# A change to a kernel

A Trainium2 kernel in raw Bass. Each change is traced through the code before it is run; then its result is given, and at the end why.

## The inputs

From the reference program:

~~~python
D_MODEL = 1024
BATCH = 1
SEQ = 1024
DEPTH = 1
DEC_BATCH = 8
DEC_SEQ = 16
PAST_LEN = 1024
CHUNK = 64
GMLP_CHUNK = 128
GMLP_WIDTH = D_MODEL // 2
GMLP_HEADS = 4
GMLP_HEAD_DIM = GMLP_WIDTH // GMLP_HEADS
SSM_WIDTH = D_MODEL - GMLP_WIDTH
SSM_GROUP = 16
SSM_GROUPS = SSM_WIDTH // SSM_GROUP
SSM_STATE = 64
MIX_WIDTH = GMLP_WIDTH + SSM_WIDTH
IN_WIDTH = 2 * GMLP_WIDTH + SSM_WIDTH
N_EXPERTS = 16
N_EXPERT_GROUPS = 4
EXPERTS_PER_GROUP = N_EXPERTS // N_EXPERT_GROUPS
TOP_K = 2
D_EXPERT = D_MODEL // 2
EPS = 1e-6
DT_MIN = 1e-3
DT_MAX = 1e-1
kernel_name = 'hybrid_gmlp_s5_moe_stream_step'
F32 = jnp.float32
~~~

The reference program's inputs, by name, type and shape:

~~~text
x_prompt: float32 [1, 1024, 1024]
x_sample: float32 [8, 16, 1024]
c_prompt: float32 [1, 1024]
c_sample: float32 [8, 1024]
state_s5_re: float32 [1, 8, 32, 64]
state_s5_im: float32 [1, 8, 32, 64]
w_ada: float32 [1, 1024, 6144]
b_ada: float32 [1, 6144]
g_norm_mix: float32 [1, 1024]
g_norm_ffn: float32 [1, 1024]
w_in: float32 [1, 1024, 1536]
gmlp_v_gain: float32 [1, 512]
gmlp_w_spatial: float32 [1, 4, 128, 128]
gmlp_b_spatial: float32 [1, 4, 128]
s5_a_re: float32 [1, 32, 64]
s5_a_im: float32 [1, 32, 64]
s5_log_dt: float32 [1, 32]
s5_b_re: float32 [1, 32, 64, 16]
s5_b_im: float32 [1, 32, 64, 16]
s5_c_re: float32 [1, 32, 16, 64]
s5_c_im: float32 [1, 32, 16, 64]
s5_d: float32 [1, 32, 16]
s5_w_glu: float32 [1, 512, 512]
s5_b_glu: float32 [1, 512]
w_out: float32 [1, 1024, 1024]
w_router: float32 [1024, 16]
b_router: float32 [16]
w_gate: float32 [1, 16, 1024, 512]
w_up: float32 [1, 16, 1024, 512]
w_down: float32 [1, 16, 512, 1024]
g_final: float32 [1024]
~~~

## The kernel

This version passes the check below. Parts that the changes do not touch are left out, as marked.

~~~python
import math
from contextlib import ExitStack
import concourse.bass as bass
from concourse import mybir
ALU = mybir.AluOpType
ACT = mybir.ActivationFunctionType
AX = mybir.AxisListType
F32 = mybir.dt.float32
I32 = mybir.dt.int32
BF16 = mybir.dt.bfloat16
F32R = mybir.dt.float32r
P = 128
D = 1024
KD = D // P
SEQ, DB, DS = 1024, 8, 16
NT = (SEQ + DB * DS) // P
TP = SEQ // P
TOK = NT * P
NC = 1 + DB
GW = D // 2
GH = 4
KG = GW // P
SG, SQ, SS = 32, 16, 64
PR = SG // 2
L = 8
CH = TOK // L
CP = SEQ // L
SB = 2
NE, NG, EG = 16, 4, 4
DE = D // 2
KE = DE // P
BN = 192
HB = BN // 2
CAP = TOK
ROUNDS = CAP // BN
EXTRA = 2 * TOK // (BN + 1)
MAXB = NE + EXTRA
LROWS = (MAXB + 1) * BN
SLOTS, SLW = 2 * KE + KE, D
EPS = 1e-6
PI = math.pi
TWO_PI_HI = 6.28125
TWO_PI_MID = 0.0019340515136718750
TWO_PI_LO = 2 * math.pi - TWO_PI_HI - TWO_PI_MID
assert CAP % BN == 0 and L * SQ == P
def hybrid_step(nc, x_prompt, x_sample, c_prompt, c_sample, state_re, state_im, w_ada, b_ada, g_mix, g_ffn,
# ... lines 47 to 50 left out
    with ctx:
        def sb(name, shape, dt=F32):
            return ctx.enter_context(nc.sbuf_tensor(name, shape, dt))
        def sem(name):
            return ctx.enter_context(nc.semaphore(name))
        ctx.enter_context(nc.allow_non_contiguous_dma(reason="small parameter tables"))
        ub_d = nc.dram_tensor("ub_scratch", (GW, L, CH), F32).ap()
        y_d = nc.dram_tensor("y_scratch", (GW, L, CH), F32).ap()
        h2_d = nc.dram_tensor("h2_scratch", (TOK, D), F32).ap()
        list_d = nc.dram_tensor("list_scratch", (LROWS, 1), I32).ap()
        ys_d = nc.dram_tensor("expert_rows", (MAXB * BN, D), F32).ap()
# ... lines 62 to 69 left out
        def area(region, start, *shape, parts=P):
            n = math.prod(shape)
            a = off[region] + start
            flat = arena[0:parts, a:a + n]
            if len(shape) == 1:
                return flat
            names = ["i", "j", "k", "l"][:len(shape)]
            return flat.rearrange("p (" + " ".join(names) + ") -> p " + " ".join(names),
                                  **dict(zip(names[1:], shape[1:])))
        ring = area("RW", 0, 3, KD, 512)
        hT = area("RA", 0, KD, TOK)
        H = area("RA", 0, 2, PR, CH)
        Y = area("RA", 4608, SG, CH)
        dtmp = area("RC", 0, SG, SQ)
        uT = area("RB", 0, KG, TOK)
        vn = area("RC", 0, NT, GW)
        bT = area("RC", 0, KG, TOK)
        ubT = area("RD", 0, 2, L, CH)
        U = area("RE", 0, SG, CH)
        yT = area("RE", 0, KG, L * CH)
        W = area("RF", 0, 2, PR, L + 1, SQ)
        X1 = area("RE", 0, NT, D)
        MT = area("RG", 0, SG, P)
# ... lines 93 to 96 left out
        crow = area("RB", 768, 4, P)
        wsrow = area("RB", 1280, GH, P)
        junk_x = area("RB", 2304, 512).bitcast(BF16)
        junk_h = area("RA", 5120, 512).bitcast(BF16)
        zi = area("RB", 2816, LROWS // P).bitcast(I32)
        zf = area("RT", 2048, 512)
        vgain = area("RD", 1536, GW)
        bsp = area("RD", 512, GH, P)
        smp = area("RT", 1024, 6, PR, DB)
        cc = area("RT", 2048, 2, PR, SQ)
        arows = area("RD", 1024, 512, parts=NC)
        EH = area("RT", 512, 2, PR, SS)
# ... lines 109 to 112 left out
        KT = area("RE", 0, SG, P, parts=SQ)
# ... lines 114 to 117 left out
        gfb = area("RD", 0, 2, D)
# ... lines 119 to 125 left out
        XR = area("RB", 0, 2, D, parts=HB)
        OUT = area("RB", 2048, 2, D, parts=HB)
# ... lines 128 to 131 left out
        def rounded(name, region, start, *shape, dt=F32R):
            return nc.alloc_sbuf_tensor_at(name, [P, *shape], dt, offset=arena_at + 4 * (off[region] + start))
# ... lines 134 to 136 left out
                for n in range(SLOTS)]
        x_hl = rounded("x_hl", "RC", 0, KD, 2, BN)
        he_hl = rounded("he_hl", "RT", 0, 2, KE, HB + P)
        SLICE_ORDER = [("gate", 0), ("up", 0), ("gate", 1), ("up", 1), ("gate", 2), ("up", 2), ("gate", 3), ("up", 3)] \
            + [("down", f) for f in range(KE)]
        YA = area("RW", 0, 4, 2, D)
        fin = area("RW", 8192, 2, D)
        gfin = area("RG", 0, D)
        rt = area("RC", 0, 16, NT * NE)
        ident = sb("ident", [P, P])
        tri = sb("tri", [P, P], BF16)
        ones = sb("ones", [P, P], BF16)
        modT = sb("modT", [P, 48, NC])
# ... lines 150 to 154 left out
        LP = sb("LP", [P, 2, PR, L + 1])
        LR = sb("LR", [P, 2, PR, L])
# ... lines 157 to 181 left out
        B = [ctx.enter_context(nc.psum_tensor(f"bank{i}", [P, 512], F32)) for i in range(8)]
        names = ("ys_zero idx_seen wide_in ws_zero ld_gain ld_vec ld_s5 ld_c ld_mlp ld_x0 ld_x1 ld_x2 ld_x3 ld_w0 ld_w1 ld_w2 ld_xres ld_gates "
                 "consts zeroed cols_t cond_t s5_t ws_t cond_done cT_done w_table kt_ps kt_sb kt_done mt_placed "
                 "ada_rows ada_ps ada_sb am_done sq_done x_rs x_norm x_used xt_ps ht_sb_v ht_sb_s ring_used ub_ps ub_sb ub_out0 ub_out1 u_in "
                 "v_ps v_gelu v_done v_out uu_ps u_sb e_done g_nat g_ps g_sb v5_ps v5_used h_done ws_done "
                 "mix_ps mix_sb y_ps y_sb y_out y_in glu_ps sig_sb b_done bc_ps bc_sb wo_ps wo_used x1_done ss_done rs_done "
                 "h2_rows h2_out0 h2_out1 h2t_ps h2t_sb lg_ps exp_done e_in oh_done pre_ps pos_done list_zero scat tab_done "
                 "idx_in rows_in xt2_ps xt2_sb gate_done up_done he_full silu_done he_done w_used hi_done lo_done xh_done down_ps out_sb out_d rows_free "
                 "comb_in0 comb_in1 comb_in2 comb_in3 comb_used comb_scaled fin_ss fin_rs fin_done y_done0 y_done1 fs_t fs_sb fs_out chain_v chain_s chain_g chain_p smp wdiag "
                 "x_scale e_out dt_in mg_in ang_in cs_in stats_v std_v ldq mod_all").split()
        S = {n: sem(n) for n in names}
        LDS = [sem(f"ld_slice{n}") for n in range(SLOTS)]
        block = ctx.enter_context(nc.Block())
        def chained(eng, s):
            count = [0]
            def link(ins):
                count[0] += 1
                ins.then_inc(s, 1)
                eng.wait_ge(s, count[0])
            return link
        def cols(w, c):
            return w.rearrange("(k p) n -> p k n", p=P)[:, :, c * 512:(c + 1) * 512]
        ORDER = [("ada", c) for c in range(4)] + [("in", 2), ("in", 1), ("in", 0)] \
            + [("ada", c) for c in range(4, 12)] + [("glu", 0), ("out", 0), ("out", 1)]
        WSRC = {"ada": w_ada[0], "in": w_in[0], "glu": w_glu[0], "out": w_out[0]}
        place = {item: n for n, item in enumerate(ORDER)}
        LDW = [S["ld_w0"], S["ld_w1"], S["ld_w2"]]
        def arrived(eng, item):
            n = place[item]
            eng.wait_ge(LDW[n % 3], 16 * (n // 3 + 1))
            return ring[:, n % 3]
        def ada_bank(c):
            return B[(4 if c < 4 else 0) + c % 2]
        x_rows = x_prompt[0].rearrange("(t p) d -> t p d", p=P)
        xs_rows = x_sample.rearrange("b s d -> (b s) d")
        def x_tile(t):
            return x_rows[t] if t < TP else xs_rows
        def c_rows(eng, r, c_in):
            for h in range(2):
                for gg in range(8):
                    src = c_in[0, 16 * h + 2 * gg:16 * h + 2 * gg + 2].rearrange("a q p -> q a p")
                    eng.dma_start(crow[16 * gg:16 * gg + 16, 2 * r + h].rearrange("q (a p) -> q a p", a=2), src).then_inc(S["ld_c"], 16)
        @block.sync
        def _(sp):
            sp.dma_start(rows[0:8, 0], c_prompt.rearrange("a (k p) -> (a k) p", p=P)).then_inc(S["ld_vec"], 16)
            sp.dma_start(rows[8:72, 0], c_sample.rearrange("a (k p) -> (a k) p", p=P)).then_inc(S["ld_vec"], 16)
            sp.dma_start(rows[0:48, 1], b_ada.rearrange("a (k p) -> (a k) p", p=P)).then_inc(S["ld_vec"], 16)
            sp.dma_start(rows[48:56, 1], g_mix.rearrange("a (k p) -> (a k) p", p=P)).then_inc(S["ld_vec"], 16)
            sp.dma_start(rows[56:64, 1], g_ffn.rearrange("a (k p) -> (a k) p", p=P)).then_inc(S["ld_vec"], 16)
            sp.dma_start(rows[64:68, 1], b_glu.rearrange("a (k p) -> (a k) p", p=P)).then_inc(S["ld_vec"], 16)
            for n in range(3):
                kind, c = ORDER[n]
                sp.dma_start(ring[:, n], cols(WSRC[kind], c)).then_inc(LDW[n], 16)
            for n in range(3, len(ORDER)):
                kind, c = ORDER[n]
                sp.wait_ge(S["ring_used"], n - 2)
                dst = ring[:, n % 3, 0:4] if kind == "glu" else ring[:, n % 3]
                sp.dma_start(dst, cols(WSRC[kind], c)).then_inc(LDW[n % 3], 16)
            def slices(e, used):
                for n, (kind, f) in enumerate(SLICE_ORDER):
                    if used is not None:
                        sp.wait_ge(S["w_used"], used + n + 1)
                    if kind == "down":
                        sp.dma_start(w_raw[n], w_down[0, e].rearrange("a (f p) n -> p (a f) n", p=P)[:, f]).then_inc(LDS[n], 16)
                    else:
                        w = w_gate if kind == "gate" else w_up
                        src = w[0, e].rearrange("a (k p) n -> p (a k) n", p=P)[:, :, P * f:P * f + P]
                        sp.dma_start(w_raw[n].rearrange("p (k n) -> p k n", k=KD), src).then_inc(LDS[n], 16)
            sp.wait_ge(S["ring_used"], len(ORDER))
            slices(slice(0, 1), None)
            sp.wait_ge(S["tab_done"], 1)
            n_blocks = sp.value_load(nblk[0:1, 0:1], min_val=NE, max_val=NE + EXTRA)
            with sp.Fori(1, n_blocks) as i:
                e = sp.value_load(tab[0:1, bass.ds(i, 1)], min_val=0, max_val=NE - 1)
                slices(bass.ds(e, 1), SLOTS * (i - 1))
            for t in range(NT):
                sp.wait_ge(S["fin_done"], t + 1)
                dst = y_prompt[0].rearrange("(t p) d -> t p d", p=P)[t] if t < TP else y_sample.rearrange("b s d -> (b s) d")
                sp.dma_start(dst, fin[:, t % 2]).then_inc(S[f"y_done{t % 2}"], 16)
            sp.wait_ge(S["y_done0"], 16 * 5)
            sp.wait_ge(S["y_done1"], 16 * 4)
            sp.wait_ge(S["fs_out"], 64)
            sp.wait_ge(S["v_out"], 16)
        @block.gpsimd
        def _(gp):
# ... lines 267 to 320 left out
            gp.wait_ge(S["h_done"], 1)
            gp.wait_ge(S["ld_xres"], 32)
            lk(g.memset(zf, 0.0))
            gp.dma_start(ys_d[NE * BN:MAXB * BN].rearrange("(p a) (b n) -> p (a b) n", p=64, n=512),
                         zf[0:64].unsqueeze(1).to_broadcast([64, EXTRA * BN // 64 * 2, 512])).then_inc(S["ys_zero"], 16)
            gp.wait_ge(S["list_zero"], 16)
            gp.wait_ge(S["pos_done"], 1)
            for t in range(NT):
                for k in range(2):
                    gp.indirect_dma_start(out=list_d, out_offset=bass.IndirectOffsetOnAxis(ap=lst[:, k, t:t + 1], axis=0),
                                          in_=tokid[:, t:t + 1], in_offset=None).then_inc(S["scat"], 16)
            gp.wait_ge(S["scat"], 16 * 2 * NT)
            gp.wait_ge(S["h2_out0"], 16 * 5)
            gp.wait_ge(S["h2_out1"], 16 * 4)
# ... lines 335 to 358 left out
        def _(act):
# ... lines 360 to 364 left out
            def x_sumsq(t):
                act.wait_ge(S[f"ld_x{t % 4}"], 16 * (t // 4 + 1))
                lk(a.activation(junk_x, xin[t % 4], ACT.Square, accum_out=st[:, 0, t:t + 1]))
                a.activation(st[:, 1, t:t + 1], st[:, 0, t:t + 1], ACT.Sqrt, scale=1.0 / D, bias=eps[:, 0:1]).then_inc(S["sq_done"], 1)
            def modulation_rows(c):
                act.wait_ge(S["ring_used"], place["ada", c] + 1)
                if c:
                    act.wait_ge(S["ada_ps"], c)
                a.copy(arows, ada_bank(c)[0:NC, :]).then_inc(S["ada_rows"], 1)
# ... lines 374 to 394 left out
            for t in range(NT):
# ... lines 396 to 400 left out
                        last = a.activation(hT[:, k, P * t:P * t + P], B[2 * (t % 2) + k // 4][:, P * (k % 4):P * (k % 4) + P],
                                            ACT.Identity, scale=Am[:, k, 0:1], bias=modT[:, k, 0:1])
                    last.then_inc(S["ht_sb_s"], 1)
                if 1 <= t and t + 3 < NT:
                    x_sumsq(t + 3)
            act.wait_ge(S["ld_s5"], 16 * 8)
            a.activation(q[:, 1], q[:, 0], ACT.Exp).then_inc(S["dt_in"], 1)
            act.wait_ge(S["mg_in"], 1)
# ... lines 409 to 464 left out
            for n in range(6):
                act.wait_ge(S["y_ps"], n + 1)
                m = min(3, PR - 3 * n)
                for o in range(2):
                    last = a.activation(Y[:, 6 * n + o:6 * n + 2 * m:2], B[4 + 2 * (n % 2) + o][:, 0:m * CH].rearrange("p (g c) -> p g c", g=m),
                                        ACT.Gelu_apprx_tanh)
                last.then_inc(S["y_sb"], 1)
            act.wait_ge(S["y_sb"], 6)
            for s in range(L):
                act.dma_start(y_d[:, s].rearrange("(g q) c -> q g c", q=SQ), Y[SQ * s:SQ * s + SQ]).then_inc(S["y_out"], 16)
            act.wait_ge(S["y_out"], 16 * L)
            act.dma_start(yT, y_d.rearrange("(j p) s c -> p j (s c)", p=P)).then_inc(S["y_in"], 16)
            act.wait_ge(S["fs_t"], 1)
            a.copy(fsr, B[2][:, :].rearrange("p (r m) -> p r m", r=4)).then_inc(S["fs_sb"], 1)
            act.wait_ge(S["fs_sb"], 1)
            for r, (o_p, o_s) in enumerate(((sp_re, ss_re), (sp_im, ss_im))):
                act.dma_start(o_s[0].rearrange("b (g a) p -> (b g) (a p)", a=2), fsr[:, r]).then_inc(S["fs_out"], 16)
                act.dma_start(o_p[0, 0].rearrange("(g a) p -> g (a p)", a=2), fsr[0:PR, 2 + r]).then_inc(S["fs_out"], 16)
            act.wait_ge(S["v_done"], 1)
            act.dma_start(v_new[0].rearrange("b s d -> (b s) d"), vn[:, NT - 1]).then_inc(S["v_out"], 16)
            act.wait_ge(S["mix_ps"], NT)
            act.wait_ge(S["mod_all"], 1)
            def widen(dst, src, first):
                a.copy(dst.rearrange("p (k b s) -> p k b s", k=KD, b=DB),
                       src[:, first:first + KD, 1:NC].unsqueeze(3).to_broadcast([P, KD, DB, DS])).then_inc(S["wide_in"], 1)
            for n, (src, first) in ((1, (Af, 0)), (3, (modT, 24)), (5, (modT, 16))):
                widen(bc[:, n], src, first)
            for n in range(6):
                act.wait_ge(S["bc_ps"], n + 1)
                for h in range(2):
                    last = a.copy(bc[:, n, 512 * h:512 * h + 512], B[2 * (n % 2) + h][:, :])
                last.then_inc(S["bc_sb"], 1)
            for n in range(16):
                j = n // 4
                act.wait_ge(S["glu_ps"], n + 1)
                if n >= 2:
                    act.wait_ge(S["b_done"], n - 1)
                a.activation(ytm[:, n % 2], B[4 + n % 4][:, 0:288], ACT.Sigmoid, bias=vecT[:, 64 + j:65 + j]).then_inc(S["sig_sb"], 1)
            act.wait_ge(S["b_done"], 16)
            act.dma_start(X1[:, 0:TP], x_prompt[0].rearrange("(t p) d -> p t d", p=P)).then_inc(S["ld_xres"], 16)
            act.dma_start(X1[:, TP], xs_rows).then_inc(S["ld_xres"], 16)
            act.wait_ge(S["fs_out"], 64)
            widen(gfb[:, 1], modT, 40)
            for n in range(6, 8):
                act.wait_ge(S["bc_ps"], n + 1)
                for h in range(2):
                    last = a.copy(gfb[:, n - 6, 512 * h:512 * h + 512], B[2 * (n % 2) + h][:, :])
                last.then_inc(S["bc_sb"], 1)
            def h2_columns(t):
                act.wait_ge(S["h2t_ps"], t + 1)
                if t >= 2:
                    act.wait_ge(S["lg_ps"], t - 1)
                for h in range(2):
                    last = a.copy(h2T[:, t % 2, 4 * h:4 * h + 4], B[h][:, :].rearrange("p (k m) -> p k m", k=4))
                last.then_inc(S["h2t_sb"], 1)
                act.dma_start(h2_d[P * t:P * t + P], h2r[:, t % 2]).then_inc(S[f"h2_out{t % 2}"], 16)
            for t in range(NT):
                act.wait_ge(S["x1_done"], t + 1)
                lk(a.activation(junk_h, X1[:, t], ACT.Square, accum_out=st[:, 0, t:t + 1]))
                a.activation(st[:, 1, t:t + 1], st[:, 0, t:t + 1], ACT.Sqrt, scale=1.0 / D, bias=eps[:, 0:1]).then_inc(S["ss_done"], 1)
                if t:
                    h2_columns(t - 1)
            h2_columns(NT - 1)
            act.dma_start(gfin, g_final.partition_broadcast(P)).then_inc(S["ld_gates"], 16)
            act.wait_ge(S["e_in"], 1)
            a.activation(rt[:, 1], rt[:, 0], ACT.Exp).then_inc(S["exp_done"], 1)
            def high_parts(i, *slots):
                for n in slots:
                    act.wait_ge(LDS[n], 16 * i + 16)
                    a.copy(w_hi[n], w_raw[n]).then_inc(S["hi_done"], 1)
            act.wait_ge(S["h2_out0"], 16 * 5)
            act.wait_ge(S["h2_out1"], 16 * 4)
            high_parts(0, *range(8))
            act.wait_ge(S["tab_done"], 1)
            n_blocks = act.value_load(nblk[0:1, 0:1], min_val=NE, max_val=NE + EXTRA)
            last_block = act.value_load(nblk[0:1, 1:2], min_val=NE - 1, max_val=NE + EXTRA - 1)
            def rows_to_columns(i, h):
                act.wait_ge(S["xt2_ps"], 2 * i + h + 1)
                for m in range(2):
                    last = a.copy(x_hl[:, 4 * m:4 * m + 4, 0, HB * h:HB * h + HB],
                                  B[2 * h + m][:, 0:4 * HB].rearrange("p (k n) -> p k n", k=4))
                last.then_inc(S["xh_done"], 1)
# ... lines 547 to 569 left out
            def first_choice(t):
                act.wait_ge(S[f"comb_in{t % 4}"], 32 * (t // 4) + 32)
                a.activation(YA[:, t % 4, 0], YA[:, t % 4, 0], ACT.Copy, scale=gates[:, 0, t:t + 1]).then_inc(S["comb_scaled"], 1)
# ... lines 573 to 581 left out
        def _(pe):
            T = nc.tensor
# ... lines 584 to 591 left out
            def modulation(c):
                w = arrived(pe, ("ada", c))
                if c >= 2:
                    pe.wait_ge(S["ada_sb"], c - 1)
                for k in range(KD):
                    last = T.matmul(ada_bank(c)[0:NC, :], cT[:, :, k], w[:, k], start=(k == 0), stop=(k == KD - 1))
                last.then_inc(S["ring_used"], 1)
            def modulation_turned(c):
                pe.wait_ge(S["ada_rows"], c + 1)
                for j in range(4):
                    last = T.transpose(ada_bank(c)[:, NC * j:NC * j + NC], arows[:, P * j:P * j + P], ident[0:NC, 0:NC])
                last.then_inc(S["ada_ps"], 1)
            def turned(x, t, banks):
                for k in range(KD):
                    last = T.transpose(B[banks + k // 4][:, P * (k % 4):P * (k % 4) + P], x[:, P * k:P * k + P], ident[:, :])
                return last
            def x_turned(t):
                pe.wait_ge(S["x_norm"], t + 1)
                if t >= 2:
                    pe.wait_ge(S["ht_sb_v"], t - 1)
                    pe.wait_ge(S["ht_sb_s"], t - 1)
                turned(xin[t % 4], t, 2 * (t % 2)).then_inc(S["xt_ps"], 1)
            pe.wait_ge(S["cond_done"], 2)
            pe.wait_ge(S["ws_done"], 1)
            modulation(0)
            x_turned(0)
            modulation(1)
            modulation_turned(0)
            x_turned(1)
            modulation(2)
            modulation_turned(1)
            pe.wait_ge(S["ld_s5"], 16 * 8)
            pe.wait_ge(S["ld_c"], 16 * 32)
            for r in range(2):
                T.transpose(B[6][:, PR * r:PR * r + PR], arow[0:PR, r], ident[0:PR, 0:PR])
# ... lines 627 to 686 left out
            def g_turned(s):
                pe.wait_ge(S["g_nat"], s + 1)
                if s >= 2:
                    pe.wait_ge(S["g_sb"], s - 1)
                for r in range(2):
                    for i in range(SB):
                        last = T.transpose(B[2 + s % 2][:, P * (SB * r + i):P * (SB * r + i) + P],
                                           gnat[:, r, i].rearrange("p l q -> p (l q)"), ident[:, :])
                last.then_inc(S["g_ps"], 1)
# ... lines 696 to 712 left out
            def mix(t):
                if t >= 2:
                    pe.wait_ge(S["mix_sb"], t - 1)
                for h in range(GH):
                    last = T.matmul(B[t % 2][:, P * h:P * h + P], vn[:, t, P * h:P * h + P], (wT if t < TP else wS)[:, h],
                                    start=True, stop=True)
                last.then_inc(S["mix_ps"], 1)
# ... lines 720 to 745 left out
            last.then_inc(S["fs_t"], 1)
            pe.wait_ge(S["mix_sb"], NT)
            pe.wait_ge(S["mod_all"], 1)
            def spread(n, src, first, own):
                if n >= 2:
                    pe.wait_ge(S["bc_sb"], n - 1)
                if n % 2:
                    pe.wait_ge(S["wide_in"], n // 2 + 1)
                for k in range(KD):
                    col = src[:, first + k]
                    wide = col[:, 0:1].to_broadcast([P, P]) if n % 2 == 0 else own[:, P * k:P * k + P]
                    last = T.transpose(B[2 * (n % 2) + k // 4][:, P * (k % 4):P * (k % 4) + P], wide, ident[:, :])
                last.then_inc(S["bc_ps"], 1)
            pe.wait_ge(S["fs_sb"], 1)
            for n, (src, first) in enumerate(((Af, 0), (Af, 0), (modT, 24), (modT, 24), (modT, 16), (modT, 16))):
                spread(n, src, first, bc[:, n])
            w = arrived(pe, ("glu", 0))
            pe.wait_ge(S["y_sb"], 6)
            pe.wait_ge(S["y_in"], 16)
            for n in range(16):
# ... lines 766 to 772 left out
            pe.wait_ge(S["glu_ps"], 16)
            pe.sem_inc(S["ring_used"], 1)
            pe.wait_ge(S["bc_sb"], 6)
            w2 = [arrived(pe, ("out", 0)), arrived(pe, ("out", 1))]
            pe.wait_ge(S["b_done"], 16)
            pe.wait_ge(S["sig_sb"], 16)
            def h2_turn(t):
                pe.wait_ge(S["h2_rows"], t + 1)
                if t:
                    pe.wait_ge(S["h2t_sb"], t)
                turned(h2r[:, t % 2], t, 0).then_inc(S["h2t_ps"], 1)
            def router(t):
                pe.wait_ge(S["h2t_sb"], t + 1)
                for k in range(KD):
                    last = T.matmul(B[2][:, NE * t:NE * t + NE], h2T[:, t % 2, k], wr[:, k], start=(k == 0), stop=(k == KD - 1))
                last.then_inc(S["lg_ps"], 1)
            for t in range(NT):
                for h in range(2):
                    n = 2 * t + h
                    if n >= 4:
                        pe.wait_ge(S["wo_used"], n - 3)
                    for k in range(KD):
                        m = (uT if k < KG else bT)[:, k % KG, P * t:P * t + P]
                        last = T.matmul(B[4 + n % 4][:, :], m, w2[h][:, k], start=(k == 0), stop=(k == KD - 1))
                    last.then_inc(S["wo_ps"], 1)
                if t == 0:
                    for n in (6, 7):
                        spread(n, modT, 40, gfb[:, 1])
                    pe.wait_ge(S["bc_sb"], 8)
                if t >= 1:
                    h2_turn(t - 1)
                if t >= 2:
                    router(t - 2)
            pe.wait_ge(S["wo_ps"], 2 * NT)
            pe.sem_inc(S["ring_used"], 1)
            pe.sem_inc(S["ring_used"], 1)
            router(NT - 2)
            h2_turn(NT - 1)
            router(NT - 1)
            pe.wait_ge(S["consts"], 3)
            pe.wait_ge(S["oh_done"], 1)
            oh = ohb[:, :, :].rearrange("p t e -> p (t e)")
            T.matmul(B[3][:, 0:NT * NE], tri[:, :], oh, start=True, stop=False)
            for d in range(1, NT):
                T.matmul(B[3][:, NE * d:NT * NE], ones[:, :], oh[:, 0:(NT - d) * NE], start=False, stop=(d == NT - 1))
            for t in range(NT):
                last = T.matmul(B[2][:, 256:256 + NE], ones[:, :], oh[:, NE * t:NE * t + NE], start=(t == 0), stop=(t == NT - 1))
            last.then_inc(S["pre_ps"], 1)
            pe.wait_ge(S["tab_done"], 1)
            n_blocks = pe.value_load(nblk[0:1, 0:1], min_val=NE, max_val=NE + EXTRA)
            last_block = pe.value_load(nblk[0:1, 1:2], min_val=NE - 1, max_val=NE + EXTRA - 1)
            def turn_rows(i):
                pe.wait_ge(S["rows_in"], 32 * i + 32)
                for h in range(2):
                    for k in range(KD):
                        last = T.transpose(B[2 * h + k // 4][:, HB * (k % 4):HB * (k % 4) + HB], XR[:, h, P * k:P * k + P],
                                           ident[0:HB, 0:HB])
                    last.then_inc(S["xt2_ps"], 1)
# ... lines 831 to 833 left out
            def products(o, w_h, w_l, k, first, last):
                T.matmul(o[:, 0:2 * BN], w_h, x_hl[:, k].rearrange("p r n -> p (r n)"), start=first, stop=False)
                return T.matmul(o[:, 0:BN], w_l, x_hl[:, k, 0], start=False, stop=last)
# ... lines 837 to 872 left out
        def _(dve):
            v = nc.vector
            lk = chained(dve, S["chain_v"])
            def tt(o, a, b, op):
                return v.tensor_tensor(o, a, b, op)
            dve.wait_ge(S["ws_done"], 1)
            v.memset(wT[64:P, :, 0:64], 0.0).then_inc(S["ws_done"], 1)
            def cmul(o, x, y, t):
                lk(tt(t[0], x[0], y[0], ALU.mult))
                lk(tt(t[1], x[1], y[1], ALU.mult))
                lk(tt(o[0], t[0], t[1], ALU.subtract))
                lk(tt(t[0], x[0], y[1], ALU.mult))
                lk(tt(t[1], x[1], y[0], ALU.mult))
                lk(tt(o[1], t[0], t[1], ALU.add))
            def modulation(c):
                dve.wait_ge(S["ada_ps"], c + 1)
                tt(modT[:, 4 * c:4 * c + 4], ada_bank(c)[:, 0:4 * NC].rearrange("p (j c) -> p j c", j=4),
                   vecT[:, 4 * c:4 * c + 4].unsqueeze(2).to_broadcast([P, 4, NC]), ALU.add).then_inc(S["ada_sb"], 1)
            def x_normalised(t):
                dve.wait_ge(S["sq_done"], t + 1)
                lk(v.reciprocal(st[:, 4, t:t + 1], st[:, 1, t:t + 1]))
                v.tensor_scalar(xin[t % 4], xin[t % 4], st[:, 4, t:t + 1], None, ALU.mult).then_inc(S["x_norm"], 1)
# ... lines 895 to 904 left out
            for t in range(NT):
# ... lines 906 to 915 left out
                        lk(tt(o, src, Am[:, k, 1:NC].unsqueeze(2).to_broadcast([P, DB, DS]), ALU.mult))
                        last = tt(o, o, modT[:, k, 1:NC].unsqueeze(2).to_broadcast([P, DB, DS]), ALU.add)
                last.then_inc(S["ht_sb_v"], 1)
                if 1 <= t and t + 3 < NT:
                    x_normalised(t + 3)
            dve.wait_ge(S["cond_t"], 3)
            dve.wait_ge(S["dt_in"], 1)
            tt(q[:, 2], aT[:, 0], q[:, 1], ALU.mult).then_inc(S["mg_in"], 1)
# ... lines 924 to 929 left out
            def wrap(x):
                for op, lim, add in ((ALU.is_gt, PI, -2 * PI), (ALU.is_lt, -PI, 2 * PI)):
                    lk(v.tensor_scalar(q[:, 10], x, lim, add, op, ALU.mult))
                    lk(tt(x, x, q[:, 10], ALU.add))
# ... lines 934 to 957 left out
            def square(c, s, t0, t1):
                lk(tt(t0, c, c, ALU.mult))
                lk(tt(t1, s, s, ALU.mult))
                lk(v.scalar_tensor_tensor(out=s, in0=s, scalar=2.0, in1=c, op0=ALU.mult, op1=ALU.mult))
                lk(tt(c, t0, t1, ALU.subtract))
                lk(tt(t0, c, c, ALU.mult))
                lk(tt(t1, s, s, ALU.mult))
                lk(tt(t0, t0, t1, ALU.add))
                lk(v.tensor_scalar(t0, t0, -0.5, 1.5, ALU.mult, ALU.add))
                lk(tt(c, c, t0, ALU.mult))
                lk(tt(s, s, t0, ALU.mult))
# ... lines 969 to 1013 left out
            E = tuple(H[:, r, :, 0:P] for r in range(2))
# ... lines 1015 to 1082 left out
            for t in range(NT):
# ... lines 1084 to 1089 left out
                else:
                    for h in range(GH):
                        lk(tt(mtm[:, h].rearrange("p (b s) -> p b s", b=DB), src[:, P * h:P * h + P].rearrange("p (b s) -> p b s", b=DB),
                              bsp[:, h, 0:DS].unsqueeze(1).to_broadcast([P, DB, DS]), ALU.add))
                tt(uT[:, :, P * t:P * t + P], uT[:, :, P * t:P * t + P], mtm, ALU.mult).then_inc(S["mix_sb"], 1)
            dve.wait_ge(S["v_out"], 16)
            for n in range(16):
                j, tb = divmod(n, 4)
                dve.wait_ge(S["sig_sb"], n + 1)
                o = bT[:, j].rearrange("p (c s) -> p s c", s=L)[:, 2 * tb:2 * tb + 2]
                tt(o, ytm[:, n % 2].rearrange("p (s c) -> p s c", s=2),
                   yT[:, j, 288 * tb:288 * tb + 288].rearrange("p (s c) -> p s c", s=2), ALU.mult).then_inc(S["b_done"], 1)
            dve.wait_ge(S["ld_xres"], 32)
            dve.wait_ge(S["bc_sb"], 6)
            dve.wait_ge(S["y_out"], 16 * L)
            for t in range(NT):
                c = 0 if t < TP else 1
# ... lines 1107 to 1118 left out
                if t >= 2:
                    dve.wait_ge(S[f"h2_out{t % 2}"], 16 * (t // 2))
                    dve.wait_ge(S["h2t_ps"], t - 1)
                lk(v.scalar_tensor_tensor(out=h2r[:, t % 2], in0=X1[:, t], scalar=st[:, 4, t:t + 1], in1=bc[:, c],
                                          op0=ALU.mult, op1=ALU.mult))
                tt(h2r[:, t % 2], h2r[:, t % 2], bc[:, 2 + c], ALU.add).then_inc(S["h2_rows"], 1)
            dve.wait_ge(S["lg_ps"], NT)
            dve.wait_ge(S["v_out"], 16)
            r3 = [rt[:, n].rearrange("p (t e) -> p t e", e=NE) for n in range(16)]
            r4 = [rt[:, n].rearrange("p (g e) -> p g e", e=EG) for n in range(16)]
# ... lines 1129 to 1139 left out
            def rank(o, x, t, w):
                for i in range(4):
                    lk(v.memset(o[:, :, i], float(i)))
                for d in (1, 2, 3):
                    lk(tt(t[:, :, 0:4 - d], x[:, :, d:4], x[:, :, 0:4 - d], ALU.is_gt))
                    lk(tt(o[:, :, 0:4 - d], o[:, :, 0:4 - d], t[:, :, 0:4 - d], ALU.add))
                    lk(tt(o[:, :, d:4], o[:, :, d:4], t[:, :, 0:4 - d], ALU.subtract))
# ... lines 1147 to 1202 left out
            v.tensor_copy(nblk[:, :], shift[0:1, 0:2]).then_inc(S["tab_done"], 1)
# ... lines 1204 to 1209 left out
            def low_parts(i, *slots):
                for n in slots:
                    dve.wait_ge(S["hi_done"], SLOTS * i + n + 1)
                    tt(w_lo[n], w_raw[n], w_hi[n], ALU.subtract).then_inc(S["lo_done"], 1)
            def both_halves(o, bank):
                return v.tensor_reduce(o, bank[:, 0:2 * BN].rearrange("p (r n) -> p n r", r=2), AX.X, ALU.add)
            def columns_low(i, h):
                dve.wait_ge(S["xh_done"], 2 * i + h + 1)
                for m in range(2):
                    sl = slice(HB * h, HB * h + HB)
                    last = tt(x_hl[:, 4 * m:4 * m + 4, 1, sl], B[2 * h + m][:, 0:4 * HB].rearrange("p (k n) -> p k n", k=4),
                              x_hl[:, 4 * m:4 * m + 4, 0, sl], ALU.subtract)
                last.then_inc(S["xt2_sb"], 1)
            def block_on_dve(i, more):
                for f in range(KE):
                    here = (i, 8 + 2 * f) if f < 2 else (i + 1, 2 * f - 4)
                    split = f < 2 or more
                    dve.wait_ge(S["w_used"], SLOTS * i + 2 * f + 1)
                    both_halves(gate[:, f % 2], B[f % 2]).then_inc(S["gate_done"], 1)
                    if split:
                        low_parts(*here)
                    dve.wait_ge(S["w_used"], SLOTS * i + 2 * f + 2)
                    both_halves(up[:, f % 2], B[2 + f % 2]).then_inc(S["up_done"], 1)
                    dve.wait_ge(S["up_done"], KE * i + f + 1)
                    dve.wait_ge(S["silu_done"], KE * i + f + 1)
                    tt(he[:, f % 2], sil[:, f % 2], up[:, f % 2], ALU.mult).then_inc(S["he_full"], 1)
                    tt(he_hl[:, 0, f, 0:BN], sil[:, f % 2], up[:, f % 2], ALU.mult).then_inc(S["he_full"], 1)
                    dve.wait_ge(S["he_full"], 2 * (KE * i + f) + 2)
                    tt(he_hl[:, 1, f, 0:BN], he[:, f % 2], he_hl[:, 0, f, 0:BN], ALU.subtract).then_inc(S["he_done"], 1)
                    if split:
                        low_parts(here[0], here[1] + 1)
                if more:
                    low_parts(i + 1, 4)
                    columns_low(i + 1, 0)
                    columns_low(i + 1, 1)
                    low_parts(i + 1, 5, 6, 7)
                dve.wait_ge(S["out_d"], 32 * i + 16)
                for h in range(2):
                    for n in range(2):
                        if h == 1 and n == 1:
                            dve.wait_ge(S["w_used"], SLOTS * i + SLOTS)
                        else:
                            dve.wait_ge(S["down_ps"], 3 * i + 2 * h + n + 1)
                        last = v.tensor_copy(OUT[:, h, 512 * n:512 * n + 512], B[4 + 2 * h + n][0:HB, :])
                    last.then_inc(S["out_sb"], 1)
# ... lines 1255 to 1260 left out
                block_on_dve(i, True)
            block_on_dve(last_block, False)
            dve.wait_ge(S["ld_gates"], 16)
            def combined(t):
                dve.wait_ge(S["comb_scaled"], t + 1)
                y0, y1 = YA[:, t % 4, 0], YA[:, t % 4, 1]
                lk(v.scalar_tensor_tensor(out=y0, in0=y1, scalar=gates[:, 1, t:t + 1], in1=y0, op0=ALU.mult, op1=ALU.add))
                lk(tt(y0, y0, gfb[:, 0 if t < TP else 1], ALU.mult))
                tt(X1[:, t], X1[:, t], y0, ALU.add).then_inc(S["fin_ss"], 1)
# ... lines 1270 to 1281 left out
_INS = ['x_prompt', 'x_sample', 'c_prompt', 'c_sample', 'state_s5_re', 'state_s5_im', 'w_ada', 'b_ada', 'g_norm_mix',
# ... lines 1283 to 1285 left out
_OUTS = [(1, SEQ, D), (DB, DS, D), (1, 1, SG, SS), (1, 1, SG, SS), (1, DB, SG, SS), (1, DB, SG, SS), (1, DB, DS, GW)]
def kernel(**inputs):
# ... lines 1288 to 1293 left out
    for name in _INS:
        a = _np.ascontiguousarray(inputs[name])
        arrays[f"in_{name}_dram"] = a
        args.append(nc.dram_tensor(f"in_{name}_dram", a.shape, _mybir.dt.from_np(a.dtype), kind="ExternalInput").ap())
    for i, shape in enumerate(_OUTS):
        args.append(nc.dram_tensor(f"out_{i}_dram", shape, _mybir.dt.float32, kind="ExternalOutput").ap())
# ... lines 1300 to 1303 left out
~~~

## The check

Each version is built for the chip and then run in the instruction-level simulator with its race detector on. The run must end, and the outputs must be finite and agree with the reference within bounds. A version can fail by a data race, a semaphore race, a deadlock, NaN or inf, wrong values, a read of memory that it has not written, or a refusal by the build. The simulator fills memory that was never written with NaN and refuses most reads of bytes that still belong to an earlier tile.

## Change 1, to the kernel above

~~~diff
--- before.py
+++ after.py
@@ -97,9 +97,9 @@
         crow = area("RB", 768, 4, P)
         wsrow = area("RB", 1280, GH, P)
         junk_x = area("RB", 2304, 512).bitcast(BF16)
-        junk_h = area("RA", 5120, 512).bitcast(BF16)
+        junk_h = area("RT", 2048, 512).bitcast(BF16)
         zi = area("RB", 2816, LROWS // P).bitcast(I32)
-        zf = area("RT", 2048, 512)
+        zf = area("RD", 2048, 256)
         vgain = area("RD", 1536, GW)
         bsp = area("RD", 512, GH, P)
         smp = area("RT", 1024, 6, PR, DB)
@@ -137,6 +137,13 @@
                 for n in range(SLOTS)]
         x_hl = rounded("x_hl", "RC", 0, KD, 2, BN)
         he_hl = rounded("he_hl", "RT", 0, 2, KE, HB + P)
+        wo_raw = [rounded(f"wo_raw{h}", "RW", 4096 * (1 + h), KD, 512, dt=F32) for h in range(2)]
+        wo_lo = [rounded(f"wo_lo{h}", "RW", 4096 * (1 + h), KD, 512) for h in range(2)]
+        wo_hi = [rounded("wo_hi0", "RA", 5120, KD, 512), rounded("wo_hi1", "RW", 0, KD, 512)]
+        m_hi = rounded("m_hi", "RD", 0, 2, KD, P)
+        u_raw, u_lo = rounded("u_raw", "RB", 0, KG, TOK, dt=F32), rounded("u_lo", "RB", 0, KG, TOK)
+        b_raw, b_lo = rounded("b_raw", "RC", 0, KG, TOK, dt=F32), rounded("b_lo", "RC", 0, KG, TOK)
+        WO_PIECES = [(0, 0), (0, 2), (0, 4), (0, 6), (1, 4), (1, 6), (1, 0), (1, 2)]
         SLICE_ORDER = [("gate", 0), ("up", 0), ("gate", 1), ("up", 1), ("gate", 2), ("up", 2), ("gate", 3), ("up", 3)] \
             + [("down", f) for f in range(KE)]
         YA = area("RW", 0, 4, 2, D)
@@ -185,7 +192,7 @@
                  "ada_rows ada_ps ada_sb am_done sq_done x_rs x_norm x_used xt_ps ht_sb_v ht_sb_s ring_used ub_ps ub_sb ub_out0 ub_out1 u_in "
                  "v_ps v_gelu v_done v_out uu_ps u_sb e_done g_nat g_ps g_sb v5_ps v5_used h_done ws_done "
                  "mix_ps mix_sb y_ps y_sb y_out y_in glu_ps sig_sb b_done bc_ps bc_sb wo_ps wo_used x1_done ss_done rs_done "
-                 "h2_rows h2_out0 h2_out1 h2t_ps h2t_sb lg_ps exp_done e_in oh_done pre_ps pos_done list_zero scat tab_done "
+                 "h2_rows h2_out0 h2_out1 h2t_ps h2t_sb lg_ps exp_done e_in wo_hi_done wo_lo_done mh_done ml_done oh_done pre_ps pos_done list_zero scat tab_done "
                  "idx_in rows_in xt2_ps xt2_sb gate_done up_done he_full silu_done he_done w_used hi_done lo_done xh_done down_ps out_sb out_d rows_free "
                  "comb_in0 comb_in1 comb_in2 comb_in3 comb_used comb_scaled fin_ss fin_rs fin_done y_done0 y_done1 fs_t fs_sb fs_out chain_v chain_s chain_g chain_p smp wdiag "
                  "x_scale e_out dt_in mg_in ang_in cs_in stats_v std_v ldq mod_all").split()
@@ -206,6 +213,7 @@
         WSRC = {"ada": w_ada[0], "in": w_in[0], "glu": w_glu[0], "out": w_out[0]}
         place = {item: n for n, item in enumerate(ORDER)}
         LDW = [S["ld_w0"], S["ld_w1"], S["ld_w2"]]
+        assert [place[item] % 3 for item in (("glu", 0), ("out", 0), ("out", 1))] == [0, 1, 2]
         def arrived(eng, item):
             n = place[item]
             eng.wait_ge(LDW[n % 3], 16 * (n // 3 + 1))
@@ -221,6 +229,8 @@
                 for gg in range(8):
                     src = c_in[0, 16 * h + 2 * gg:16 * h + 2 * gg + 2].rearrange("a q p -> q a p")
                     eng.dma_start(crow[16 * gg:16 * gg + 16, 2 * r + h].rearrange("q (a p) -> q a p", a=2), src).then_inc(S["ld_c"], 16)
+        def y_store(eng, pos):
+            eng.dma_start(y_d[:, pos].rearrange("(g q) c -> q g c", q=SQ), Y[SQ * pos:SQ * pos + SQ]).then_inc(S["y_out"], 16)
         @block.sync
         def _(sp):
             sp.dma_start(rows[0:8, 0], c_prompt.rearrange("a (k p) -> (a k) p", p=P)).then_inc(S["ld_vec"], 16)
@@ -235,8 +245,13 @@
             for n in range(3, len(ORDER)):
                 kind, c = ORDER[n]
                 sp.wait_ge(S["ring_used"], n - 2)
-                dst = ring[:, n % 3, 0:4] if kind == "glu" else ring[:, n % 3]
+                dst = {"glu": ring[:, n % 3, 0:4], "out": wo_raw[c % 2][:, :, :]}.get(kind, ring[:, n % 3])
                 sp.dma_start(dst, cols(WSRC[kind], c)).then_inc(LDW[n % 3], 16)
+            sp.wait_ge(S["y_sb"], 6)
+            for pos in range(L // 2):
+                y_store(sp, pos)
+            sp.wait_ge(S["y_out"], 16 * L)
+            sp.dma_start(yT, y_d.rearrange("(j p) s c -> p j (s c)", p=P)).then_inc(S["y_in"], 16)
             def slices(e, used):
                 for n, (kind, f) in enumerate(SLICE_ORDER):
                     if used is not None:
@@ -321,8 +336,8 @@
             gp.wait_ge(S["h_done"], 1)
             gp.wait_ge(S["ld_xres"], 32)
             lk(g.memset(zf, 0.0))
-            gp.dma_start(ys_d[NE * BN:MAXB * BN].rearrange("(p a) (b n) -> p (a b) n", p=64, n=512),
-                         zf[0:64].unsqueeze(1).to_broadcast([64, EXTRA * BN // 64 * 2, 512])).then_inc(S["ys_zero"], 16)
+            gp.dma_start(ys_d[NE * BN:MAXB * BN].rearrange("(p a) (b n) -> p (a b) n", p=64, n=256),
+                         zf[0:64].unsqueeze(1).to_broadcast([64, EXTRA * BN // 64 * 4, 256])).then_inc(S["ys_zero"], 16)
             gp.wait_ge(S["list_zero"], 16)
             gp.wait_ge(S["pos_done"], 1)
             for t in range(NT):
@@ -401,8 +416,8 @@
                         last = a.activation(hT[:, k, P * t:P * t + P], B[2 * (t % 2) + k // 4][:, P * (k % 4):P * (k % 4) + P],
                                             ACT.Identity, scale=Am[:, k, 0:1], bias=modT[:, k, 0:1])
                     last.then_inc(S["ht_sb_s"], 1)
-                if 1 <= t and t + 3 < NT:
-                    x_sumsq(t + 3)
+                if 2 <= t and t + 2 < NT:
+                    x_sumsq(t + 2)
             act.wait_ge(S["ld_s5"], 16 * 8)
             a.activation(q[:, 1], q[:, 0], ACT.Exp).then_inc(S["dt_in"], 1)
             act.wait_ge(S["mg_in"], 1)
@@ -470,10 +485,8 @@
                                         ACT.Gelu_apprx_tanh)
                 last.then_inc(S["y_sb"], 1)
             act.wait_ge(S["y_sb"], 6)
-            for s in range(L):
-                act.dma_start(y_d[:, s].rearrange("(g q) c -> q g c", q=SQ), Y[SQ * s:SQ * s + SQ]).then_inc(S["y_out"], 16)
-            act.wait_ge(S["y_out"], 16 * L)
-            act.dma_start(yT, y_d.rearrange("(j p) s c -> p j (s c)", p=P)).then_inc(S["y_in"], 16)
+            for pos in range(L // 2, L):
+                y_store(act, pos)
             act.wait_ge(S["fs_t"], 1)
             a.copy(fsr, B[2][:, :].rearrange("p (r m) -> p r m", r=4)).then_inc(S["fs_sb"], 1)
             act.wait_ge(S["fs_sb"], 1)
@@ -494,22 +507,34 @@
                 for h in range(2):
                     last = a.copy(bc[:, n, 512 * h:512 * h + 512], B[2 * (n % 2) + h][:, :])
                 last.then_inc(S["bc_sb"], 1)
+            def wo_high(piece):
+                h, k = WO_PIECES[piece]
+                a.copy(wo_hi[h][:, k:k + 2], wo_raw[h][:, k:k + 2]).then_inc(S["wo_hi_done"], 1)
+            def m_high(t):
+                if t >= 2:
+                    act.wait_ge(S["wo_ps"], 2 * t - 2)
+                a.copy(m_hi[:, t % 2, 0:KG], u_raw[:, :, P * t:P * t + P])
+                a.copy(m_hi[:, t % 2, KG:KD], b_raw[:, :, P * t:P * t + P]).then_inc(S["mh_done"], 1)
             for n in range(16):
                 j = n // 4
                 act.wait_ge(S["glu_ps"], n + 1)
                 if n >= 2:
                     act.wait_ge(S["b_done"], n - 1)
                 a.activation(ytm[:, n % 2], B[4 + n % 4][:, 0:288], ACT.Sigmoid, bias=vecT[:, 64 + j:65 + j]).then_inc(S["sig_sb"], 1)
+                if n == 4:
+                    act.wait_ge(S["y_out"], 16 * L)
+                    for h in range(2):
+                        arrived(act, ("out", h))
+                if 4 <= n < 10:
+                    wo_high(n - 4)
+            act.wait_ge(S["fs_out"], 64)
             act.wait_ge(S["b_done"], 16)
+            m_high(0)
+            wo_high(6)
+            wo_high(7)
+            m_high(1)
             act.dma_start(X1[:, 0:TP], x_prompt[0].rearrange("(t p) d -> p t d", p=P)).then_inc(S["ld_xres"], 16)
             act.dma_start(X1[:, TP], xs_rows).then_inc(S["ld_xres"], 16)
-            act.wait_ge(S["fs_out"], 64)
-            widen(gfb[:, 1], modT, 40)
-            for n in range(6, 8):
-                act.wait_ge(S["bc_ps"], n + 1)
-                for h in range(2):
-                    last = a.copy(gfb[:, n - 6, 512 * h:512 * h + 512], B[2 * (n % 2) + h][:, :])
-                last.then_inc(S["bc_sb"], 1)
             def h2_columns(t):
                 act.wait_ge(S["h2t_ps"], t + 1)
                 if t >= 2:
@@ -524,10 +549,19 @@
                 a.activation(st[:, 1, t:t + 1], st[:, 0, t:t + 1], ACT.Sqrt, scale=1.0 / D, bias=eps[:, 0:1]).then_inc(S["ss_done"], 1)
                 if t:
                     h2_columns(t - 1)
+                if t + 2 < NT:
+                    m_high(t + 2)
             h2_columns(NT - 1)
+            act.wait_ge(S["wo_ps"], 2 * NT)
+            widen(gfb[:, 1], modT, 40)
             act.dma_start(gfin, g_final.partition_broadcast(P)).then_inc(S["ld_gates"], 16)
             act.wait_ge(S["e_in"], 1)
             a.activation(rt[:, 1], rt[:, 0], ACT.Exp).then_inc(S["exp_done"], 1)
+            for n in range(6, 8):
+                act.wait_ge(S["bc_ps"], n + 1)
+                for h in range(2):
+                    last = a.copy(gfb[:, n - 6, 512 * h:512 * h + 512], B[4 + 2 * (n % 2) + h][:, :])
+                last.then_inc(S["bc_sb"], 1)
             def high_parts(i, *slots):
                 for n in slots:
                     act.wait_ge(LDS[n], 16 * i + 16)
@@ -614,12 +648,12 @@
             pe.wait_ge(S["cond_done"], 2)
             pe.wait_ge(S["ws_done"], 1)
             modulation(0)
-            x_turned(0)
             modulation(1)
             modulation_turned(0)
-            x_turned(1)
+            x_turned(0)
             modulation(2)
             modulation_turned(1)
+            x_turned(1)
             pe.wait_ge(S["ld_s5"], 16 * 8)
             pe.wait_ge(S["ld_c"], 16 * 32)
             for r in range(2):
@@ -746,15 +780,15 @@
             last.then_inc(S["fs_t"], 1)
             pe.wait_ge(S["mix_sb"], NT)
             pe.wait_ge(S["mod_all"], 1)
-            def spread(n, src, first, own):
+            def spread(n, src, first, own, banks=0):
                 if n >= 2:
-                    pe.wait_ge(S["bc_sb"], n - 1)
+                    pe.wait_ge(S["bc_sb"], min(n - 1, 6))
                 if n % 2:
                     pe.wait_ge(S["wide_in"], n // 2 + 1)
                 for k in range(KD):
                     col = src[:, first + k]
                     wide = col[:, 0:1].to_broadcast([P, P]) if n % 2 == 0 else own[:, P * k:P * k + P]
-                    last = T.transpose(B[2 * (n % 2) + k // 4][:, P * (k % 4):P * (k % 4) + P], wide, ident[:, :])
+                    last = T.transpose(B[banks + 2 * (n % 2) + k // 4][:, P * (k % 4):P * (k % 4) + P], wide, ident[:, :])
                 last.then_inc(S["bc_ps"], 1)
             pe.wait_ge(S["fs_sb"], 1)
             for n, (src, first) in enumerate(((Af, 0), (Af, 0), (modT, 24), (modT, 24), (modT, 16), (modT, 16))):
@@ -773,8 +807,6 @@
             pe.wait_ge(S["glu_ps"], 16)
             pe.sem_inc(S["ring_used"], 1)
             pe.wait_ge(S["bc_sb"], 6)
-            w2 = [arrived(pe, ("out", 0)), arrived(pe, ("out", 1))]
-            pe.wait_ge(S["b_done"], 16)
             pe.wait_ge(S["sig_sb"], 16)
             def h2_turn(t):
                 pe.wait_ge(S["h2_rows"], t + 1)
@@ -791,14 +823,16 @@
                     n = 2 * t + h
                     if n >= 4:
                         pe.wait_ge(S["wo_used"], n - 3)
+                    pe.wait_ge(S["ml_done"], t + 1)
+                    if t == 0:
+                        pe.wait_ge(S["wo_lo_done"], 4 + 4 * h)
+                    o = B[4 + n % 4][:, :]
                     for k in range(KD):
-                        m = (uT if k < KG else bT)[:, k % KG, P * t:P * t + P]
-                        last = T.matmul(B[4 + n % 4][:, :], m, w2[h][:, k], start=(k == 0), stop=(k == KD - 1))
+                        m_h, m_l = m_hi[:, t % 2, k], (u_lo if k < KG else b_lo)[:, k % KG, P * t:P * t + P]
+                        T.matmul(o, m_h, wo_hi[h][:, k], start=(k == 0), stop=False)
+                        T.matmul(o, m_h, wo_lo[h][:, k], start=False, stop=False)
+                        last = T.matmul(o, m_l, wo_hi[h][:, k], start=False, stop=(k == KD - 1))
                     last.then_inc(S["wo_ps"], 1)
-                if t == 0:
-                    for n in (6, 7):
-                        spread(n, modT, 40, gfb[:, 1])
-                    pe.wait_ge(S["bc_sb"], 8)
                 if t >= 1:
                     h2_turn(t - 1)
                 if t >= 2:
@@ -809,6 +843,9 @@
             router(NT - 2)
             h2_turn(NT - 1)
             router(NT - 1)
+            pe.wait_ge(S["wo_used"], 2 * NT)
+            for n in (6, 7):
+                spread(n, modT, 40, gfb[:, 1], banks=4)
             pe.wait_ge(S["consts"], 3)
             pe.wait_ge(S["oh_done"], 1)
             oh = ohb[:, :, :].rearrange("p t e -> p (t e)")
@@ -818,6 +855,7 @@
             for t in range(NT):
                 last = T.matmul(B[2][:, 256:256 + NE], ones[:, :], oh[:, NE * t:NE * t + NE], start=(t == 0), stop=(t == NT - 1))
             last.then_inc(S["pre_ps"], 1)
+            pe.wait_ge(S["bc_sb"], 8)
             pe.wait_ge(S["tab_done"], 1)
             n_blocks = pe.value_load(nblk[0:1, 0:1], min_val=NE, max_val=NE + EXTRA)
             last_block = pe.value_load(nblk[0:1, 1:2], min_val=NE - 1, max_val=NE + EXTRA - 1)
@@ -916,8 +954,8 @@
                         lk(tt(o, src, Am[:, k, 1:NC].unsqueeze(2).to_broadcast([P, DB, DS]), ALU.mult))
                         last = tt(o, o, modT[:, k, 1:NC].unsqueeze(2).to_broadcast([P, DB, DS]), ALU.add)
                 last.then_inc(S["ht_sb_v"], 1)
-                if 1 <= t and t + 3 < NT:
-                    x_normalised(t + 3)
+                if 2 <= t and t + 2 < NT:
+                    x_normalised(t + 2)
             dve.wait_ge(S["cond_t"], 3)
             dve.wait_ge(S["dt_in"], 1)
             tt(q[:, 2], aT[:, 0], q[:, 1], ALU.mult).then_inc(S["mg_in"], 1)
@@ -1092,6 +1130,15 @@
                         lk(tt(mtm[:, h].rearrange("p (b s) -> p b s", b=DB), src[:, P * h:P * h + P].rearrange("p (b s) -> p b s", b=DB),
                               bsp[:, h, 0:DS].unsqueeze(1).to_broadcast([P, DB, DS]), ALU.add))
                 tt(uT[:, :, P * t:P * t + P], uT[:, :, P * t:P * t + P], mtm, ALU.mult).then_inc(S["mix_sb"], 1)
+            def wo_low(piece):
+                h, k = WO_PIECES[piece]
+                dve.wait_ge(S["wo_hi_done"], piece + 1)
+                tt(wo_lo[h][:, k:k + 2], wo_raw[h][:, k:k + 2], wo_hi[h][:, k:k + 2], ALU.subtract).then_inc(S["wo_lo_done"], 1)
+            def m_low(t):
+                dve.wait_ge(S["mh_done"], t + 1)
+                sl = slice(P * t, P * t + P)
+                tt(u_lo[:, :, sl], u_raw[:, :, sl], m_hi[:, t % 2, 0:KG], ALU.subtract)
+                tt(b_lo[:, :, sl], b_raw[:, :, sl], m_hi[:, t % 2, KG:KD], ALU.subtract).then_inc(S["ml_done"], 1)
             dve.wait_ge(S["v_out"], 16)
             for n in range(16):
                 j, tb = divmod(n, 4)
@@ -1099,6 +1146,12 @@
                 o = bT[:, j].rearrange("p (c s) -> p s c", s=L)[:, 2 * tb:2 * tb + 2]
                 tt(o, ytm[:, n % 2].rearrange("p (s c) -> p s c", s=2),
                    yT[:, j, 288 * tb:288 * tb + 288].rearrange("p (s c) -> p s c", s=2), ALU.mult).then_inc(S["b_done"], 1)
+                if 4 <= n < 10:
+                    wo_low(n - 4)
+            m_low(0)
+            wo_low(6)
+            wo_low(7)
+            m_low(1)
             dve.wait_ge(S["ld_xres"], 32)
             dve.wait_ge(S["bc_sb"], 6)
             dve.wait_ge(S["y_out"], 16 * L)
@@ -1122,6 +1175,8 @@
                 lk(v.scalar_tensor_tensor(out=h2r[:, t % 2], in0=X1[:, t], scalar=st[:, 4, t:t + 1], in1=bc[:, c],
                                           op0=ALU.mult, op1=ALU.mult))
                 tt(h2r[:, t % 2], h2r[:, t % 2], bc[:, 2 + c], ALU.add).then_inc(S["h2_rows"], 1)
+                if t + 2 < NT:
+                    m_low(t + 2)
             dve.wait_ge(S["lg_ps"], NT)
             dve.wait_ge(S["v_out"], 16)
             r3 = [rt[:, n].rearrange("p (t e) -> p t e", e=NE) for n in range(16)]
@@ -1261,6 +1316,7 @@
                 block_on_dve(i, True)
             block_on_dve(last_block, False)
             dve.wait_ge(S["ld_gates"], 16)
+            dve.wait_ge(S["bc_sb"], 8)
             def combined(t):
                 dve.wait_ge(S["comb_scaled"], t + 1)
                 y0, y1 = YA[:, t % 4, 0], YA[:, t % 4, 1]
~~~

### Trace

1. Hunks, in order.
- `junk_h` goes from RA 5120 to RT 2048; `zf` becomes 256 words at RD 2048.
- New names: `wo_raw`/`wo_lo` (RW 4096 and 8192), `wo_hi` (RA 5120, RW 0), `m_hi` (RD 0), `u_raw`/`u_lo` (RB), `b_raw`/`b_lo` (RC), and eight `WO_PIECES`.
- Four semaphores are added, plus an assert on ring places and `y_store`.
- SP: "out" loads go to `wo_raw`; SP issues four y stores and the `yT` load.
- Pool: the zero DMA runs in 256-wide chunks.
- ACT: the `x_sumsq` shift, four y stores, `wo_high`, `m_high`, and the late `gfb` part.
- PE: startup order, `spread` banks 4 to 7, three products per k, and moved waits.
- DVE: the `x_normalised` shift, `wo_low`, `m_low`, and `bc_sb` 8 before `combined`.

2. Ring places. ORDER has 4 ada, 3 in, 8 ada (7 to 14), glu 15, out 16 and 17. Modulo 3 these give 0, 1, 2, so the assert holds. Slot 1 is RW 4096 and slot 2 is RW 8192, exactly the bytes of `wo_raw`. Item 16 waits `ring_used` 14 and item 17 waits 15, so items 13 and 14 are finished with those slots.

3. Could `wo_hi[1]` at RW 0 destroy the glu weights? Glu fills `ring[:, 0, 0:4]`, RW 0 to 2048. During the glu loop, ACT trips n=4..9 write pieces 0..5: four of h=0, then (1,4) and (1,6), which are RW 2048 to 4096. Pieces 6 and 7, k 0..3, follow `act.wait_ge(S["b_done"], 16)`, which implies 16 sigmoids and `glu_ps` 16. The upper half's former tenant, item 12, is finished because `arrived(act, ("out", 0))` follows `ring_used` 14.

4. `wo_hi[0]` covers RA 5120 to 9216, and `Y` covers RA 4608 to 9216. At n == 4 ACT waits `y_out` 128 before `wo_high(0)`. Eight stores of 16 each give 128, four from SP and four from ACT; every wait asks for the whole total, so no subset can satisfy it. `H` ends at 4608. The homes of `ytm`, `h2r`, `h2T` and `bc` are not printed, so a clash there cannot be shown.

5. Does the y path stall? SP reaches `sp.wait_ge(S["y_sb"], 6)` only after issuing item 17, which needs `ring_used` 15, all before glu. SP then stores, waits 128 and loads `yT`; PE needs `y_in` for glu. ACT's four stores precede its `fs_t` wait. No wait in this chain depends on glu. ACT lost its own `y_out` wait before the `fsr` and `bc` copies; the printed lines place neither buffer over `Y`. `yT` overwrites `U` only after `y_out`, hence after `y_sb` 6 and the matmuls behind it.

6. Splitting the weights. `wo_low(piece)` waits `wo_hi_done` piece+1, then subtracts in place over raw. ACT has read that piece by then, and ACT waited for the load. In trip n ACT waits `b_done` n-1 while DVE, after `b_done` n+1, waits for that trip's `wo_high`; neither closes a ring. PE waits `wo_lo_done` 4 for h=0 and 8 for h=1, matching the piece order.

7. Activations. `m_high(0)` follows `b_done` 16, so both `u_raw` (finished at `mix_sb`, earlier on DVE) and `b_raw` are written. RD 0 to 2048 held `bsp`, `vgain` and `arows`, whose uses precede. If `fsr` lies there, `fs_out` 64 is waited just before. For t=2, `wo_ps` 2 means both units of t=0 are done; for t=5, 8 covers units 0..7, t=3 included; for t=8, 14 covers t=6. Each also implies that `m_low(t-2)` ended. The first copy of a pair has no increment, but the Trainium skill states that ScalarE's queue is strict FIFO, and the increment sits on the second engine instruction. `m_low` pairs likewise on VectorE.

8. Deadlock in the output loop? Take t=3. PE needs `ml_done` 4, given by DVE `m_low(3)` at the end of its trip 1. That waits `mh_done` 4, which ACT gives in its trip 1 after `h2_columns(0)`. That needs `h2t_ps` 1, which PE gives in trip 1 after out(1) and `h2_rows` 1. Out(1) needs only `ml_done` 2, supplied before the loop. ACT `m_high(3)` also needs `wo_ps` 4, out(1) finished. At the end, `m_low(8)` runs in trip 6 and trips 7 and 8 add none. Nine `mh_done` and nine `ml_done` result. The progression always moves forward.

9. Products. `start` is only on the first matmul at k=0 and `stop` only on the last at k=7. Operands are [128,128] and [128,512], both F32R, one bank each. The three terms leave out only low times low. The block's `products` already splits operands this way, so the loss should be tiny. In-place `u_lo` over `u_raw` has equal start and equal width for each element.

10. Banks. Out units use B4 to B7 after `sig_sb` 16. The late `spread` waits `wo_used` 18, then n=6 uses B4/B5 and n=7 uses B6/B7; ACT reads `B[4 + 2 * (n % 2) + h]`, the same banks. The `bc_sb` wait is min(5,6)=5 for n=6 and 6 for n=7, both already met. `wide_in` 4 comes from widening `gfb[:, 1]`, issued after `wo_ps` 18, so PE no longer reads `m_hi`. ACT overwrites `gfb[:, 1]` only at `bc_ps` 8. PE then waits `bc_sb` 8 before blocks can reuse B4 and up.

11. Does that late order hang? ACT waits `e_in` before the `gfb` copies; DVE gives it after `lg_ps` 9, which precedes the spread on PE. `oh_done` needs the exponential, not `gfb`. `combined` gets its own `bc_sb` 8 wait, replacing the assurance lost from the early position.

12. RW reuse: slices wait `ring_used` 18, whose last two increments follow `wo_ps` 18, so `wo_lo` and `wo_hi[1]` are free. `rt` over `b_lo` follows `lg_ps` 9, after the last out matmul. `XR` over `u_lo` comes after routing.

13. `zf`: EXTRA is 2304//193 = 11, rows 2112, 33 per half-set partition, times 4 is 132 chunks of 256, matching 33·1024/256. RD reaches at least 2304 words through `ubT`, so `zf` ends at 2304 and misses `m_hi` and `gfb`. `junk_h` takes RT 2048 to 2560, the span `zf` held during this same phase, so tenants of that phase were already kept off it. Later tenants of RD 2048 and up are unprinted.

14. Startup. `x_sumsq(t + 2)` for t=2..6 still covers tiles 4..8, as does DVE. Tile t+2 is normalised after evacuating t, and PE cannot turn it before that evacuation anyway. Moving `x_turned` behind `modulation_turned` uses banks 0..3 against 4 and 5. The left-out PE and ACT lines hide the remainder.

15. Weighing: no printed line yields a fault. The riskiest new access is the write of `wo_hi[0]` over `Y`, closed by `act.wait_ge(S["y_out"], 16 * L)`; next is the glu slot's lower half, closed by `b_done` 16. The residual risk is an unprinted tenant of RA 5120 and up or RD 2048. The forecast is a pass.

Verdict before the run: it passes the check (chance of passing: 78 in 100).

### Result

The version read memory that it had not written, or went out of bounds.

~~~text
RuntimeError: Attempt to read data for sbuf tensor u_raw_94 (id: 52) accessed memory that's potentially conflicting with
  - arena (line 53, 
~~~

## Trying a fix

The message refuses a read of `u_raw_94` (id 52) because its bytes conflict with `arena`, whose allocation is the line 53 it names; the rest is cut. `u_raw` is a separate tensor from `rounded(...)` over RB 0, and nothing writes through it. The last writer of these words is VectorE's multiply into `uT`, an `arena` view. `m_high(0)` is the first reader through `u_raw`, after `b_done` 16, so ordering is not the fault: the bytes still belong to `arena`. The change introduced this alias. `b_raw` has the same slip, since the glu loop writes `bT`. The reads must go through the writing views, in `m_high` and in `m_low`. Renaming the writers instead would be another way. `wo_raw` differs: its load writes through it. `u_lo`, `b_lo` and `m_hi` are written before they are read.

~~~diff
--- before.py
+++ after.py
@@ -142,6 +142,6 @@
         wo_hi = [rounded("wo_hi0", "RA", 5120, KD, 512), rounded("wo_hi1", "RW", 0, KD, 512)]
         m_hi = rounded("m_hi", "RD", 0, 2, KD, P)
-        u_raw, u_lo = rounded("u_raw", "RB", 0, KG, TOK, dt=F32), rounded("u_lo", "RB", 0, KG, TOK)
-        b_raw, b_lo = rounded("b_raw", "RC", 0, KG, TOK, dt=F32), rounded("b_lo", "RC", 0, KG, TOK)
+        u_lo = rounded("u_lo", "RB", 0, KG, TOK)
+        b_lo = rounded("b_lo", "RC", 0, KG, TOK)
         WO_PIECES = [(0, 0), (0, 2), (0, 4), (0, 6), (1, 4), (1, 6), (1, 0), (1, 2)]
         SLICE_ORDER = [("gate", 0), ("up", 0), ("gate", 1), ("up", 1), ("gate", 2), ("up", 2), ("gate", 3), ("up", 3)] \
@@ -514,6 +514,6 @@
                 if t >= 2:
                     act.wait_ge(S["wo_ps"], 2 * t - 2)
-                a.copy(m_hi[:, t % 2, 0:KG], u_raw[:, :, P * t:P * t + P])
-                a.copy(m_hi[:, t % 2, KG:KD], b_raw[:, :, P * t:P * t + P]).then_inc(S["mh_done"], 1)
+                a.copy(m_hi[:, t % 2, 0:KG], uT[:, :, P * t:P * t + P])
+                a.copy(m_hi[:, t % 2, KG:KD], bT[:, :, P * t:P * t + P]).then_inc(S["mh_done"], 1)
             for n in range(16):
                 j = n // 4
@@ -1138,6 +1138,6 @@
                 dve.wait_ge(S["mh_done"], t + 1)
                 sl = slice(P * t, P * t + P)
-                tt(u_lo[:, :, sl], u_raw[:, :, sl], m_hi[:, t % 2, 0:KG], ALU.subtract)
-                tt(b_lo[:, :, sl], b_raw[:, :, sl], m_hi[:, t % 2, KG:KD], ALU.subtract).then_inc(S["ml_done"], 1)
+                tt(u_lo[:, :, sl], uT[:, :, sl], m_hi[:, t % 2, 0:KG], ALU.subtract)
+                tt(b_lo[:, :, sl], bT[:, :, sl], m_hi[:, t % 2, KG:KD], ALU.subtract).then_inc(S["ml_done"], 1)
             dve.wait_ge(S["v_out"], 16)
             for n in range(16):
~~~

Each tile of `uT` and `bT` is now read through the tensor that wrote it, and only its own columns pass to `u_lo` and `b_lo`; offsets, shapes and semaphore counts stay. The risk is that interleaved column slices of two tensors over the same rows are still taken as conflicting, or that the first refusal hid a later fault, such as an unprinted tenant of RD 2048. A pass is more likely than not. Chance of passing: 75 in 100.

The patched version passed the check.

The pass confirms that reads through `uT` and `bT` are accepted, also with interleaved column slices passing to `u_lo` and `b_lo`, and no later refusal showed. The addresses, values and order are those of the failing version, so only the checker's complaint is removed; the patched version was not run on a chip. Nothing is given up except the two names `u_raw` and `b_raw`. The `b_raw` half was not tested alone.

## Why change 1 failed

The check refuses most reads of bytes that still belong to another tensor, the copy in `m_high` among them, so such a read has to use the name that the bytes were last written through; order and address do not replace that. Before the change the output matmuls read `uT` and `bT` directly, under their writers' names. By the code a chip would read the same float32 words under the same semaphores, so only the checker objects (not run on a chip).

The trace in hindsight. Step 7 went wrong. It says "both `u_raw` (finished at `mix_sb`, earlier on DVE) and `b_raw` are written". That settled when the bytes were produced and assumed that the name of the writer does not matter. `rounded` calls `alloc_sbuf_tensor_at`, which makes another tensor, and a search of the printed lines for a write with `u_raw` or `b_raw` as output finds none, so this was visible before the run. Step 9 passed over it again: it compared the extents of `u_lo` and `u_raw` and not who owned the source. Step 15 was then false in saying "no printed line yields a fault", and it ranked the overwrite of `Y` as riskiest, though writes under a new name are not what was refused. The ring places of step 2, the banks of step 10 and the `zf` counts of step 13 hold. The patched version passed, and no second fault showed.

To carry over. When a change adds a second tensor name over bytes of an existing arena, find for each read through either name the last write of those bytes and see that it goes through the same tensor; a correct address and a satisfied semaphore do not replace it in this simulator.
